# A change to a kernel

A Trainium2 kernel in raw Bass. Each change is traced through the code before it is run; then its result is given, and at the end why.

## The inputs

From the reference program:

~~~python
D_MODEL = 1024
BATCH = 1
SEQ = 256
DEPTH = 2
DEC_BATCH = 8
DEC_SEQ = 1
PAST_LEN = 2048
PAGE_SIZE = 128
N_EVEN = (DEPTH + 1) // 2
N_ODD = DEPTH // 2
GLA_HEADS = 4
GLA_DV = D_MODEL // 2 // GLA_HEADS
GLA_DK = GLA_DV // 2
GLA_KW = GLA_HEADS * GLA_DK
GLA_VW = GLA_HEADS * GLA_DV
GLA_GATE_RANK = 16
GLA_TAU = 16.0
GLA_CHUNK = 16
CONV_CH = D_MODEL // 2
CONV_WIDTH = 31
IN0_SIZES = (GLA_KW, GLA_KW, GLA_VW, GLA_VW, GLA_GATE_RANK, 2 * CONV_CH)
IN0_WIDTH = sum(IN0_SIZES)
MIX0_WIDTH = GLA_VW + CONV_CH
POOL_WINDOWS = (2, 4, 8, 16)
POOL_GROUPS = len(POOL_WINDOWS)
POOL_GC = D_MODEL // POOL_GROUPS
POOL_BUF = max(POOL_WINDOWS) - 1
MOE_GROUPS = 4
MOE_EXPERTS = 4
MOE_TOPK = 2
MOE_FF = 512
ALPHA = (2 * DEPTH) ** 0.25
BETA = (8 * DEPTH) ** -0.25
LN_EPS = 1e-5
kernel_name = "hybrid_gla_conformer_pool_hmoe_step"
~~~

The reference program's inputs, by name, type and shape:

~~~text
x_prompt: float32 [1, 256, 1024]
x_sample: float32 [8, 1, 1024]
state_gla: float32 [1, 8, 4, 64, 128]
state_conv: float32 [1, 8, 30, 512]
state_pool: float32 [1, 8, 15, 1024]
c_prompt: float32 [1, 1024]
c_sample: float32 [8, 1024]
w_ada: float32 [2, 2, 1024, 3072]
b_ada: float32 [2, 2, 3072]
ln_g: float32 [2, 2, 1024]
ln_b: float32 [2, 2, 1024]
w_in_even: float32 [1, 1024, 2576]
w_a2: float32 [1, 16, 256]
b_a: float32 [1, 256]
gla_norm_g: float32 [1, 512]
conv_w: float32 [1, 31, 512]
conv_b: float32 [1, 512]
conv_ln_g: float32 [1, 512]
conv_ln_b: float32 [1, 512]
w_out_even: float32 [1, 1024, 1024]
w_grp_pool: float32 [1, 4, 256, 256]
pool_scale: float32 [1, 1024]
w_out_odd: float32 [1, 1024, 1024]
w_coarse: float32 [2, 1024, 4]
b_coarse: float32 [2, 4]
w_fine: float32 [2, 4, 1024, 4]
b_fine: float32 [2, 4, 4]
w_gate: float32 [2, 4, 4, 1024, 512]
w_up: float32 [2, 4, 4, 1024, 512]
w_down: float32 [2, 4, 4, 512, 1024]
~~~

## The kernel

This version passes the check below. Parts that the changes do not touch are left out, as marked.

~~~python
from contextlib import ExitStack
import numpy as np
import concourse.bass as bass
from concourse import mybir
F32 = mybir.dt.float32
I32 = mybir.dt.int32
ALU = mybir.AluOpType
ACT = mybir.ActivationFunctionType
AX_X = mybir.AxisListType.X
P = 128
D = 1024
KD = D // P
SEQ = 256
NS = 8
T = SEQ + NS
TT = 3
HEADS, DK, DV = 4, 64, 128
TAPS = 31
HIST = TAPS - 1
CC = 4
PBUF = 15
WINDOWS = (2, 4, 8, 16)
EXPERTS = 16
FF = 512
KF = FF // P
C = 64
WIDE = 96
MAXCH = EXPERTS + (2 * T) // C + 1
ALPHA = (2 * 2) ** 0.25
EPS = 1e-5
TAU = 16.0
LEVELS = 7
NONE = 8192.0
FAR = 1e30
ADA_UNITS = 6
V_LNG, V_LNB, V_BA, V_GN, V_CB, V_CLG, V_CLB, V_PS, V_CW = 96, 128, 160, 162, 166, 170, 174, 178, 186
V_ALL = V_CW + TAPS * CC
K_ID, K_ONE, K_TRI = 0, 128, 256
K_MASK = 384
K_IOTA = K_MASK + 8 * 128
K_RCNT = K_IOTA + C
K_SELB = K_RCNT + 4 * SEQ
K_SELP = K_SELB + NS * C
K_SELC = K_SELP + 4 * NS
K_VALID = K_SELC + 2 * NS
K_DESC = K_VALID + TT
K_ALL = K_DESC + 4
U_ADA = [0, 11, 17, 25]
U_IN = 6
U_OE = 23
U_PRE = 31
RING = 6
U_OO = U_PRE + 3 * 16
MOE_BASE = [U_PRE, U_OO + 2]
def shape_constants():
# ... lines 56 to 58 left out
    k[:, K_ONE:K_ONE + P] = 1.0
    k[:, K_TRI:K_TRI + P] = i[:, None] < i[None, :]
    k[:, K_MASK:K_MASK + P] = np.eye(P)
    for lv in range(LEVELS):
        b = 2 ** lv
        s, t = i[:, None] // b, i[None, :] // b
        k[:, K_MASK + P * (lv + 1):K_MASK + P * (lv + 2)] = (t == s + 1) & (s % 2 == 0)
    k[:, K_IOTA:K_IOTA + C] = np.arange(C)
# ... lines 67 to 79 left out
class Steps:
    def __init__(self, eng, sem):
        self.eng, self.sem, self.value, self.done = eng, sem, {}, []
    def __call__(self, ins, signal=None):
        s = self.sem if signal is None else signal
        ins.then_inc(s, 1)
        self.value[s.name] = self.value.get(s.name, 0) + 1
        self.done.append((s, self.value[s.name]))
        return ins
    def sync(self, back=0):
        if len(self.done) > back:
            self.eng.wait_ge(*self.done[-1 - back])
def build(nc, I, O):
    with ExitStack() as ctx:
        def sb(name, shape, dt=F32):
            return ctx.enter_context(nc.sbuf_tensor(name, shape, dt))
        def sem(name):
            return ctx.enter_context(nc.semaphore(name))
        ring = sb("ring", [P, RING, 4096])
        con = sb("con", [P, K_ALL])
        vec = sb("vec", [P, V_ALL])
        x = sb("x", [P, KD, T])
        h = sb("h", [P, KD, T])
        t1 = sb("t1", [P, KD, T])
        t2 = sb("t2", [P, KD, T])
        acc = sb("acc", [P, KD, T])
        htm = sb("htm", [P, TT, D])
        stat = sb("stat", [P, T])
        ada = sb("ada", [P, 4, 24, 9])
        cT = sb("cT", [P, KD * 9 + WIDE - 9])
        wr = sb("wr", [P, 2, KD, 20])
        br = sb("br", [1, 2, 20])
        work = sb("work", [P, 9728])
        used = [0]
        def part(cols, restart=None):
            if restart is not None:
                used[0] = restart
            a = used[0]
            used[0] += cols
            assert used[0] <= 9728, used[0]
            return work[:, a:a + cols]
        q_ = part(2 * T, 0).rearrange("p (a t) -> p a t", t=T)
        k_ = part(2 * T).rearrange("p (a t) -> p a t", t=T)
        v_ = part(4 * T).rearrange("p (a t) -> p a t", t=T)
        g_ = part(4 * T).rearrange("p (a t) -> p a t", t=T)
        sg = part(4 * T).rearrange("p (a t) -> p a t", t=T)
        la = part(2 * T).rearrange("p (a t) -> p a t", t=T)
        la2 = part(2 * T).rearrange("p (a t) -> p a t", t=T)
        glu = part(CC * (HIST + T)).rearrange("p (a t) -> p a t", t=HIST + T)
        bcum = part(2 * SEQ)
        hf, t1f, t2f, af = (b[:, :, :].rearrange("p k t -> p (k t)") for b in (h, t1, t2, acc))
        dE = t1f[:, 0:4 * SEQ]
        qt = hf[:, 0:4 * SEQ].rearrange("p (a t) -> p a t", a=2)
        kt = hf[:, 4 * SEQ:8 * SEQ].rearrange("p (a t) -> p a t", a=2)
        att = t2f[:, 0:HEADS * 3 * P].rearrange("p (h b t) -> p h b t", h=HEADS, b=3)
        kltm = t2f[:, HEADS * (SEQ + P):HEADS * (SEQ + 2 * P)].rearrange("p (a n) -> p a n", a=4)
        vtm = af[:, 0:2 * FF].rearrange("p (a n) -> p a n", a=2)
        vstm = af[:, 2 * FF:3 * FF]
        cs = af[:, 0:2 * D].rearrange("p (a n) -> p a n", a=2)
        conv_prod = part(2 * FF).rearrange("p (a n) -> p a n", a=2)
        wrep = part(FF)
        alr = stat[:, :]
        asmp = part(2 * NS).rearrange("p (a t) -> p a t", a=2)
        gfin = part(2 * DV).rearrange("p (a n) -> p a n", a=2)
        conv_rows = part(FF)
        ysmp = part(CC * NS).rearrange("p (c b) -> p c b", c=CC)
        wa2 = part(SEQ)
        walr = part(KD * 16).rearrange("p (k n) -> p k n", k=KD)
        state = htm[:, 0:2, :].rearrange("p a (b n) -> p (a b) n", n=2 * DV)
        PW = 16 + SEQ
        pa = part(KD * PW, 0).rearrange("p (k t) -> p k t", k=KD)
        pb = part(KD * PW).rearrange("p (k t) -> p k t", k=KD)
        wgrp = part(4 * 2 * SEQ).rearrange("p (g c n) -> p g c n", g=4, c=2)
        pbuf = part(D)
        prow = part(D)
        psmp = part(KD * NS).rearrange("p (k b) -> p k b", k=KD)
        hg = part(KD * C, 0)
        hg_pad = part(WIDE - C)
        sel = part(TT * C)
        sel_pad = part(WIDE - C)
        selw = part(TT * C).rearrange("p (t n) -> p t n", t=TT)
        hot = [part(TT * C).rearrange("p (t n) -> p t n", t=TT) for _ in range(2)]
        sig = part(KF * C).rearrange("p (k n) -> p k n", k=KF)
        hid = part(KF * C)
        hg_x = work[:, 0:KD * C + WIDE - C]
        sel_x = work[:, KD * C + WIDE - C:(KD + TT) * C + 2 * (WIDE - C)]
        ytm = part(D)
        sct = part(T)
# ... lines 168 to 173 left out
        tabf = part(EXPERTS + 1)
        rank = part(TT * EXPERTS).rearrange("p (t n) -> p t n", t=TT)
        prod = part(TT * EXPERTS).rearrange("p (t n) -> p t n", t=TT)
        prod2 = part(TT * EXPERTS).rearrange("p (t n) -> p t n", t=TT)
        small = [part(TT * 4).rearrange("p (t n) -> p t n", t=TT) for _ in range(12)]
        one = [part(TT).rearrange("p (t n) -> p t n", n=1) for _ in range(8)]
        gslot = part(2 * TT)
        wsel = part(2 * TT)
        outb = htm
        tab = [sb(f"chunk_table{l}", [P, EXPERTS + 1], I32) for l in range(2)]
        onef = sb("onef", [P, EXPERTS])
        epsb = sb("epsb", [P, 1])
        rowsA = t2f[:, 0:3 * P].rearrange("p (a n) -> p a n", a=3)
        ident = con[:, K_ID:K_ID + P]
        ones = con[:, K_ONE:K_ONE + P]
        tri = con[:, K_TRI:K_TRI + P]
        iota = con[:, K_IOTA:K_IOTA + C]
        bank = [ctx.enter_context(nc.psum_tensor(f"bank{i}", [P, 512], F32)) for i in range(8)]
        ADA = bank[7]
        s_con, s_rows, s_x, s_c, s_small, s_state, s_hist = map(sem, (
            "constants_in", "vectors_in", "x_in", "c_in", "small_in", "state_in", "history_in"))
        s_mix1 = sem("mixer1_small_in")
        unit_in = [sem(f"slot_filled{i}") for i in range(RING)]
        s_out = sem("stored")
        act_n, dve_n, pool_n = sem("act_steps"), sem("dve_steps"), sem("pool_steps")
        ev = {}
        def E(name):
            if name not in ev:
                ev[name] = sem(name)
            return ev[name]
        def unit_free(eng, u):
            if u >= U_OO:
                eng.wait_ge(E("out1_done"), 4 * (u - U_OO + 1))
            elif u in (U_OE, U_OE + 1):
                eng.wait_ge(E("out0_done"), 4 * (u - U_OE + 1))
            elif U_IN <= u < U_IN + 5:
                eng.wait_ge(E("z_done"), Z_TILES.index((("qk", "ug", "ua", "v", "g")[u - U_IN], 3)) + 1)
            else:
                s = max(i for i in range(4) if U_ADA[i] <= u)
                eng.wait_ge(E("ada_units"), ADA_UNITS * s + u - U_ADA[s] + 1)
        def unit_ready(pe, u):
            pe.wait_ge(unit_in[u % RING], 16 * (u // RING + 1))
        def slot(u, m):
            return ring[:, u % RING, :].rearrange("p (k n) -> p k n", k=m)
        def bcast(ap, shape):
            return ap.broadcast_to(shape)
        w_in = I["w_in_even"][0]
        zcols = {"q": 0, "k": 256, "v": 512, "g": 1024, "alr": 1536, "ua": 1552, "ug": 2064}
        def ksplit(ap):
            return ap.rearrange("(k p) n -> p k n", p=P)
        stream = []
        for s in (0, ):
            stream += [ksplit(I["w_ada"][s // 2, s % 2][:, FF * n:FF * (n + 1)]) for n in range(ADA_UNITS)]
        stream += [ksplit(w_in[:, a:a + FF]) for a in (0, zcols["ug"], zcols["ua"], zcols["v"], zcols["g"])]
        for s in (1, 2):
            stream += [ksplit(I["w_ada"][s // 2, s % 2][:, FF * n:FF * (n + 1)]) for n in range(ADA_UNITS)]
        stream += [ksplit(I["w_out_even"][0][:, FF * n:FF * (n + 1)]) for n in range(2)]
        stream += [ksplit(I["w_ada"][1, 1][:, FF * n:FF * (n + 1)]) for n in range(ADA_UNITS)]
        assert len(stream) == U_PRE
        M = [{n: sem(f"{n}{l}") for n in (
            "table_ready", "hot_ready", "sel_ready", "hot_weighted", "selw_ready", "gather_done", "selwt_done",
# ... lines 235 to 237 left out
        VEC_ROWS = []
# ... lines 239 to 245 left out
        N_ROWS, N_SMALL, N_ROUTE, N_HIST = len(VEC_ROWS), 8, 14, 2
        Z_TILES = ([("alr", 0)] + [("qk", n) for n in range(4)] + [("la", n) for n in range(2)]
                   + [(nm, n) for nm in ("ug", "ua", "v", "g") for n in range(4)])
        Z_BY = ["d" if nm in ("la", "ua") else "a" for nm, _ in Z_TILES]
        Z_COUNT = {w: Z_BY.count(w) for w in "ad"}
        def z_free(eng, i):
            eng.wait_ge(E("z_copied_" + Z_BY[i]), Z_BY[:i + 1].count(Z_BY[i]))
        block = ctx.enter_context(nc.Block())
        @block.sync
        def _(sp):
            sp.dma_start(con[:, :], I["shape_constants"]).then_inc(s_con, 16)
            sp.dma_start(cs[0:1, 0, :], I["c_prompt"]).then_inc(s_c, 16)
            sp.dma_start(cs[1:9, 0, :], I["c_sample"]).then_inc(s_c, 16)
            sp.wait_ge(s_rows, 16 * N_ROWS)
            sp.wait_ge(s_x, 32)
            for u, src in enumerate(stream):
                if u >= RING:
                    unit_free(sp, u - RING)
                sp.dma_start(ring[:, u % RING, :].rearrange("p (k n) -> p k n", k=KD), src)\
                    .then_inc(unit_in[u % RING], 16)
            def expert_unit(l, i, e1):
                name = ("w_gate", "w_up", "w_down")[i]
                w = I[name][l].rearrange("g e d f -> (g e) d f")[e1]
                if not isinstance(e1, int):
                    w = w.rearrange("a d f -> (a d) f")
                return w.rearrange("(k p) n -> p k n", p=P)
            def fill_first_two(l, free):
                for n in range(RING):
                    free[n]()
                    u = MOE_BASE[l] + n
                    sp.dma_start(slot(u, KD if n % 3 < 2 else KF), expert_unit(l, n % 3, n // 3))\
                        .then_inc(unit_in[u % RING], 16)
            def fill_rest(l):
                sp.wait_ge(M[l]["table_ready"], 1)
                with sp.Fori(1, EXPERTS // 2) as ep:
                    for j in range(2):
                        e = sp.snap(2 * ep + j)
                        chunks = sp.value_load(tab[l][0:1, bass.ds(e - 1, 1)], min_val=1, max_val=MAXCH)
                        for i in range(3):
                            u = MOE_BASE[l] + 3 * j + i
                            sp.wait_ge(M[l]["gateup_done" if i < 2 else "down_done"], chunks)
                            sp.dma_start(slot(u, KD if i < 2 else KF), expert_unit(l, i, bass.ds(e, 1)))\
                                .then_inc(unit_in[u % RING], 16)
            fill_first_two(0, [lambda n=n: unit_free(sp, U_PRE + n - RING) for n in range(RING)])
            fill_rest(0)
            chunks14 = sp.value_load(tab[0][0:1, EXPERTS - 1:EXPERTS], min_val=1, max_val=MAXCH)
            chunks15 = sp.value_load(tab[0][0:1, EXPERTS:EXPERTS + 1], min_val=1, max_val=MAXCH)
            for n in range(2):
                u = U_OO + n
                sp.wait_ge(M[0]["gateup_done"], chunks14)
                sp.dma_start(slot(u, KD), ksplit(I["w_out_odd"][0][:, FF * n:FF * (n + 1)]))\
                    .then_inc(unit_in[u % RING], 16)
            fill_first_two(1, [lambda: sp.wait_ge(M[0]["down_done"], chunks14),
                               lambda: sp.wait_ge(M[0]["gateup_done"], chunks15),
                               lambda: sp.wait_ge(M[0]["gateup_done"], chunks15),
                               lambda: sp.wait_ge(M[0]["down_done"], chunks15),
                               lambda: unit_free(sp, U_OO),
                               lambda: unit_free(sp, U_OO + 1)])
            fill_rest(1)
        @block.tensor
        def _(pe):
            mm, tr = nc.tensor.matmul, nc.tensor.transpose
            def ada_unit(s, n):
                u = U_ADA[s] + n
                if n == 0:
                    pe.wait_ge(E("cT_ready"), 1)
                    if s:
                        pe.wait_ge(E("ada_copied"), s)
                unit_ready(pe, u)
                w = slot(u, KD)
                for m in range(4):
                    for k in range(KD):
                        c0 = 9 * (4 * n + m)
                        last = mm(ADA[:, c0:c0 + WIDE], w[:, k, P * m:P * (m + 1)], cT[:, 9 * k:9 * k + WIDE],
                                  start=(k == 0), stop=(k == KD - 1))
                last.then_inc(E("ada_units"), 1)
            def column_sums(name, src, dst):
                n = len(src)
                for i in range(n):
                    last = mm(dst, ones, src[i], start=(i == 0), stop=(i == n - 1))
                last.then_inc(E(name), 1)
            def layer_norm_sums(idx):
                pe.wait_ge(E("ln_r"), idx + 1)
                column_sums("ln_sum", [t1[:, k, :] for k in range(KD)], bank[0][:, 0:T])
                pe.wait_ge(E("ln_sq"), idx + 1)
                column_sums("ln_var", [t2[:, k, :] for k in range(KD)], bank[1][:, 0:T])
            def token_major(use, src):
                pe.wait_ge(E("tm_src"), use + 1)
                for t in range(TT):
                    n = min(P, T - t * P)
                    for hf in range(2):
                        b = bank[2 * t + hf]
                        for m in range(4):
                            last = tr(b[0:n, P * m:P * (m + 1)], src[:, 4 * hf + m, t * P:t * P + n], ident)
                        last.then_inc(E("tm_tr"), 1)
            def routing(l):
                for t in range(TT):
                    n = min(P, T - t * P)
                    o = bank[6][0:n, 20 * t:20 * t + 20]
                    for k in range(KD):
                        mm(o, h[:, k, t * P:t * P + n], wr[:, l, k, :], start=(k == 0), stop=False)
                    last = mm(o, ones[0:1, 0:n], br[0:1, l, :], start=False, stop=True)
                last.then_inc(E("route_logits"), 1)
            def ranks(l):
                pe.wait_ge(E("route_mask"), l + 1)
                for t in range(TT + 1):
                    o = bank[7][:, EXPERTS * t:EXPERTS * (t + 1)]
                    n = min(t + 1, TT)
                    for i in range(n):
                        last = mm(o, tri if i == t else ones, mask[:, i, :], start=(i == 0), stop=(i == n - 1))
                last.then_inc(E("route_ranks"), 1)
            def moe(l):
                m = M[l]
                G, GU, YT, ST, SC = bank[0], bank[1], (bank[3], bank[4]), bank[5], (bank[6], bank[7])
                def gather():
                    for f in range(KD):
                        n = min(WIDE, 512 - C * f)
                        for t in range(TT):
                            last = mm(G[:, C * f:C * f + n], htm[:, t, P * f:P * (f + 1)], sel_x[:, C * t:C * t + n],
                                      start=(t == 0), stop=(t == TT - 1))
                    last.then_inc(m["gather_done"], 1)
                def scatter_ready(g1):
                    pe.wait_ge(m["yt_copied_a"], g1)
                    pe.wait_ge(m["yt_copied_d"], g1)
                    pe.wait_ge(m["sct_copied"], g1)
                def scatter(f, adds):
                    pe.wait_ge(m["scatter_adds"], adds[f])
                    mm(SC[f % 2][:, 0:T], ytm[0:C, P * f:P * (f + 1)], sct[0:C, :],
                       start=True, stop=True).then_inc(m["scatter_products"], 1)
                def adds_before(g):
                    return [pe.snap((g + 1) * KD + max(f - 1, 0)) for f in range(KD)]
# ... lines 377 to 384 left out
                with pe.Fori(0, EXPERTS // 2) as ep:
                    for j in range(2):
# ... lines 387 to 391 left out
                        with pe.Fori(lo, hi) as g:
# ... lines 393 to 397 left out
                            for i, w in enumerate((wg, wu)):
                                pe.wait_ge(unit_in[(u + i) % RING], filled[i])
                                for f in range(KF):
                                    c0 = C * (KF * i + f)
                                    n = min(WIDE, 512 - c0)
                                    for k in range(KD):
# ... lines 404 to 452 left out
            for i, (name, n) in enumerate(Z_TILES):
# ... lines 454 to 456 left out
                else:
                    pe.wait_ge(E("x_copied"), KD)
                    pe.wait_ge(E("cT_ready"), 1)
                if name == "alr":
                    pe.wait_ge(s_small, 16 * N_SMALL)
# ... lines 462 to 553 left out
            for c in range(CC):
                last = tr(bank[5][0:HIST + NS, P * c:P * (c + 1)], glu[:, c, SEQ:HIST + T], ident)
            last.then_inc(E("conv_rows_tr"), 1)
            o_flat = t1[:, 0:4, :].rearrange("p a t -> p (a t)")
            sq_flat = t2[:, 0:4, :].rearrange("p a t -> p (a t)")
            OW = 4 * T // 3
            for i in range(3):
                last = mm(bank[i][:, 0:OW], ones, o_flat[:, OW * i:OW * (i + 1)], start=True, stop=True)
            last.then_inc(E("on_sum"), 1)
            pe.wait_ge(E("on_sq"), 1)
            for i in range(3):
                last = mm(bank[i][:, 0:OW], ones, sq_flat[:, OW * i:OW * (i + 1)], start=True, stop=True)
            last.then_inc(E("on_var"), 1)
            pe.wait_ge(E("cn_r"), 1)
            column_sums("cn_sum", [t1[:, 4 + c, :] for c in range(CC)], bank[3][:, 0:T])
            pe.wait_ge(E("cn_sq"), 1)
            column_sums("cn_var", [t2[:, 4 + c, :] for c in range(CC)], bank[4][:, 0:T])
            def projection(name, u, src):
                for m in range(KD):
                    if m >= 4:
                        pe.wait_ge(E(name + "_taken"), m - 3)
                    if m % 4 == 0:
                        unit_ready(pe, u + m // 4)
                    w = slot(u + m // 4, KD)
                    for k in range(KD):
                        last = mm(bank[m % 4][:, 0:T], w[:, k, P * (m % 4):P * (m % 4 + 1)], src[:, k, :],
                                  start=(k == 0), stop=(k == KD - 1))
                    last.then_inc(E(name + "_done"), 1)
            pe.wait_ge(E("out0_src"), 1)
            projection("out0", U_OE, acc)
            for n in range(3):
                ada_unit(3, n)
            pe.wait_ge(E("ln_r"), 1)
            layer_norm_sums(0)
            for n in range(3, ADA_UNITS):
                ada_unit(3, n)
            pe.wait_ge(s_mix1, 16 * N_ROUTE)
            pe.wait_ge(E("tm_src"), 1)
            routing(0)
            token_major(0, h)
            pe.wait_ge(E("ada_copied"), 4)
            ranks(0)
            pe.wait_ge(E("rank_copied"), 1)
# ... lines 597 to 600 left out
            for k in range(KD):
                last = tr(bank[4 + k // 4][0:PBUF + NS, P * (k % 4):P * (k % 4 + 1)], h[:, k, SEQ - PBUF:T], ident)
            last.then_inc(E("pool_rows_tr"), 1)
            for k in range(KD):
                last = mm(bank[6][:, NS * k:NS * (k + 1)], pbuf[0:NS * PBUF, P * k:P * (k + 1)],
                          con[0:NS * PBUF, K_SELP + NS * (k // 2):K_SELP + NS * (k // 2 + 1)], start=True, stop=True)
            last.then_inc(E("pool_hist_done"), 1)
            pe.wait_ge(E("pooled"), 1)
            for m in range(KD):
                g, hf = m // 2, m % 2
                if m >= 4:
                    pe.wait_ge(E("grp_copied"), m - 3)
                for c in range(2):
                    last = mm(bank[m % 4][:, 0:T], wgrp[:, g, c, P * hf:P * (hf + 1)], t1[:, 2 * g + c, :],
                              start=(c == 0), stop=(c == 1))
                last.then_inc(E("grp_done"), 1)
            pe.wait_ge(E("grp_copied"), KD)
            projection("out1", U_OO, t2)
            layer_norm_sums(2)
            pe.wait_ge(E("tm_src"), 2)
            routing(1)
            token_major(1, h)
            ranks(1)
            pe.wait_ge(E("rank_copied"), 2)
            moe(1)
            layer_norm_sums(3)
            token_major(2, x)
        @block.scalar
        def _(act):
            fn = nc.scalar.activation
            A = Steps(act, act_n)
            def copy(dst, src, signal=None, scale=1.0):
                return A(fn(dst, src, ACT.Copy, scale=scale), signal)
            for _, r, c, src in VEC_ROWS:
                act.dma_start(rowsA[r:r + src.shape[0], c, :], src).then_inc(s_rows, 16)
            act.dma_start(htm[:, 0:2, :], I["x_prompt"][0].rearrange("(t p) d -> p t d", p=P)).then_inc(s_x, 16)
            act.wait_ge(E("htm_zeroed"), 1)
            act.dma_start(htm[0:NS, 2, :], I["x_sample"][:, 0, :]).then_inc(s_x, 16)
            act.wait_ge(s_c, 32)
            A(fn(cs[0:9, 1, :], cs[0:9, 0, :], ACT.Sigmoid), E("c_sig"))
            for k in range(KD):
                act.wait_ge(E("x_tr"), k + 1)
                copy(x[:, k, :], bank[k % 4][:, 0:T], E("x_copied"))
            for i, (name, n) in enumerate(Z_TILES):
                if name == "v" and n == 0:
                    act.wait_ge(E("la_abs"), 1)
                    A(fn(la2, la2, ACT.Exp, scale=-1.0))
                    A.sync()
                    A(fn(la2, la2, ACT.Ln, bias=onef[:, 0:1]), E("la_ln"))
                if Z_BY[i] != "a":
                    continue
                act.wait_ge(E("z_done"), i + 1)
                b = bank[i % 6]
                if name == "alr":
                    copy(alr[0:16, :], b[0:16, 0:T], E("z_copied_a"))
                elif name == "qk" and n < 2:
                    copy(q_[:, n, :], b[:, 0:T], E("z_copied_a"), scale=DK ** -0.5)
                elif name == "qk":
                    copy(k_[:, n - 2, :], b[:, 0:T], E("z_copied_a"))
                elif name == "ug":
                    A(fn(sg[:, n, :], b[:, 0:T], ACT.Sigmoid), E("z_copied_a"))
                elif name == "v":
                    copy(v_[:, n, :], b[:, 0:T], E("z_copied_a"))
                else:
                    z_free(act, Z_TILES.index(("ua", n)))
                    A(fn(sg[:, n, :], b[:, 0:T], ACT.Sigmoid))
                    copy(g_[:, n, :], b[:, 0:T], E("z_copied_a"))
            act.wait_ge(E("la_done"), 1)
            A(fn(asmp, la[:, :, SEQ:T], ACT.Exp), E("a_exp"))
            for tt in range(2):
                act.wait_ge(E("v_tr"), tt + 1)
                copy(vtm[:, tt, :], bank[4 + tt][:, :], E("vtm_copied"))
            for s in range(1, LEVELS + 2):
                act.wait_ge(E("level_diff"), s)
                A(fn(dE[:, 2 * SEQ * (s % 2):2 * SEQ * (s % 2 + 1)], dE[:, 2 * SEQ * (s % 2):2 * SEQ * (s % 2 + 1)],
                     ACT.Exp), E("level_exp"))
            act.wait_ge(E("kl_diff"), 1)
            A(fn(dE[:, 0:2 * SEQ], dE[:, 0:2 * SEQ], ACT.Exp), E("kl_exp"))
            act.wait_ge(E("kl_ready"), 1)
            act.wait_ge(E("o_done"), 1)
            for i in range(2):
                copy(t1[:, 2 * i:2 * i + 2, 0:SEQ], bank[i][:, :].rearrange("p (a t) -> p a t", a=2), E("o_copied"))
            act.wait_ge(E("kl_tr"), 1)
            copy(kltm, bank[4][:, :].rearrange("p (a n) -> p a n", a=4), E("kl_copied"))
            act.wait_ge(E("vs_tr"), 1)
            copy(vstm[0:NS, :], bank[5][0:NS, :], E("vs_copied"))
            act.wait_ge(E("gfin_done"), 1)
            copy(gfin, bank[6][:, 0:2 * DV].rearrange("p (a n) -> p a n", a=2), E("gfin_copied"))
            act.wait_ge(E("os_done"), 1)
            for r in range(2):
                copy(t1[:, r:4:2, SEQ:T], bank[4 + r][:, 0:2 * NS].rearrange("p (a t) -> p a t", a=2), E("os_copied"))
            act.wait_ge(E("conv_rows_tr"), 1)
            copy(conv_rows[0:HIST + NS, :], bank[5][0:HIST + NS, :], E("conv_rows_copied"))
            act.wait_ge(E("on_c"), 1)
            A(fn(t2[:, 0:4, :], t1[:, 0:4, :], ACT.Square), E("on_sq"))
# ... lines 696 to 699 left out
            OW = 4 * T // 3
# ... lines 701 to 703 left out
            act.wait_ge(E("cn_var"), 1)
            A(fn(stat[:, :], bank[4][:, 0:T], ACT.Sqrt, scale=1.0 / FF, bias=epsb[:, 0:1]), E("cn_std"))
            act.wait_ge(E("cn_hat"), 1)
            for c in range(CC):
                A(fn(t2[:, 4 + c, :], t1[:, 4 + c, :], ACT.Sigmoid, scale=vec[:, V_CLG + c:V_CLG + c + 1],
                     bias=vec[:, V_CLB + c:V_CLB + c + 1]), E("cn_sig"))
            def layer_norm(idx):
                act.wait_ge(E("ln_c"), idx + 1)
                A(fn(t2[:, :, :], t1[:, :, :], ACT.Square), E("ln_sq"))
                act.wait_ge(E("ln_var"), idx + 1)
                A(fn(stat[:, :], bank[1][:, 0:T], ACT.Sqrt, scale=1.0 / D, bias=epsb[:, 0:1]), E("ln_std"))
            def token_major(use, dst):
                for t in range(TT):
                    n = min(P, T - t * P)
                    act.wait_ge(E("tm_tr"), 6 * use + 2 * t + 1)
                    copy(dst[0:n, t, 0:512], bank[2 * t][0:n, :], E("tm_a"))
            def routing(l):
                act.wait_ge(E("route_logits"), l + 1)
                act.wait_ge(E("logits_zeroed"), l + 1)
                for t in range(TT):
                    n = min(P, T - t * P)
                    copy(lg[0:n, t, :], bank[6][0:n, 20 * t:20 * t + 20])
                A.sync()
                copy(cnt[:, 0:1], con[:, 0:1], E("route_lg"))
                act.wait_ge(E("route_d1"), l + 1)
                A(fn(small[1], small[0], ACT.Exp), E("route_e1"))
                act.wait_ge(E("route_d2"), l + 1)
                A(fn(small[6], small[5], ACT.Exp), E("route_e2"))
            def moe(l):
                m = M[l]
                G, GU, YT = bank[0], bank[1], bank[3]
                flat = lambda ap: ap.rearrange("p k n -> p (k n)")
                act.wait_ge(m["table_ready"], 1)
                total = act.value_load(tab[l][0:1, EXPERTS:EXPERTS + 1], min_val=EXPERTS, max_val=MAXCH)
                act.sem_inc(m["yt_copied_a"], 1)
                act.wait_ge(m["gather_done"], 2)
                fn(hg, G[:, :], ACT.Copy).then_inc(m["hg_copied"], 1)
                with act.Fori(0, total) as g:
                    g1, g3 = act.snap(g + 1), act.snap(g + 3)
                    act.wait_ge(m["gateup_done"], g1)
                    fn(flat(sig), GU[:, 0:KF * C], ACT.Sigmoid).then_inc(m["sig_done"], 1)
                    act.wait_ge(m["gather_done"], g3)
                    fn(hg, G[:, :], ACT.Copy).then_inc(m["hg_copied"], 1)
                    act.wait_ge(m["down_done"], g1)
                    fn(ytm[0:C, 0:512], YT[0:C, :], ACT.Copy).then_inc(m["yt_copied_a"], 1)
            layer_norm(0)
            act.wait_ge(E("mix0_stored"), 1)
            routing(0)
            token_major(0, htm)
            moe(0)
            layer_norm(1)
            act.wait_ge(E("pool_rows_tr"), 1)
            for i in range(2):
                copy(prow[0:PBUF + NS, 512 * i:512 * (i + 1)], bank[4 + i][0:PBUF + NS, :], E("prow_copied"))
            for m in range(KD):
                act.wait_ge(E("grp_done"), m + 1)
                A(fn(t2[:, m, :], bank[m % 4][:, 0:T], ACT.Identity, scale=vec[:, V_PS + m:V_PS + m + 1]),
                  E("grp_copied"))
            layer_norm(2)
            routing(1)
            token_major(1, htm)
            moe(1)
            layer_norm(3)
            token_major(2, outb)
        @block.vector
        def _(dve):
            v = nc.vector
            S = Steps(dve, dve_n)
            def tt(out, a, b, op, signal=None):
                return S(v.tensor_tensor(out, a, b, op), signal)
            def ts(out, a, s1, s2, op0, op1, signal=None):
                return S(v.tensor_scalar(out, a, s1, s2, op0, op1), signal)
            def stt(out, a, s, b, op0, op1, signal=None):
                return S(v.scalar_tensor_tensor(out=out, in0=a, scalar=s, in1=b, op0=op0, op1=op1), signal)
            def one_op(out, a, s1, op, signal=None):
                return S(v.tensor_scalar(out, a, s1, None, op), signal)
            S(v.memset(htm[:, 2, :], 0.0), E("htm_zeroed"))
            S(v.memset(onef[:, :], 1.0))
            S(v.memset(epsb[:, :], EPS), E("small_consts"))
            S(v.memset(glu[:, :, 0:HIST], 0.0))
            dve.wait_ge(E("vec_tr"), 1)
            S(v.tensor_copy(vec[:, :], bank[6][:, 0:V_ALL]))
            dve.wait_ge(s_c, 32)
            dve.wait_ge(E("c_sig"), 1)
            tt(cs[0:9, 0, :], cs[0:9, 0, :], cs[0:9, 1, :], ALU.mult, E("silu_c"))
            dve.wait_ge(E("c_tr"), 1)
            S(v.memset(cT[:, 9 * KD:], 0.0))
            S(v.tensor_copy(cT[:, 0:9 * KD], bank[5][:, 0:9 * KD]), E("cT_ready"))
            def ada_copy(s):
                dve.wait_ge(E("ada_units"), ADA_UNITS * (s + 1))
                S.sync()
                tt(ada[:, s], ADA[:, 0:216].rearrange("p (m n) -> p m n", n=9),
                   vec[:, 24 * s:24 * (s + 1)].unsqueeze(2).broadcast_to([P, 24, 9]), ALU.add, E("ada_copied"))
                S.sync()
                one_op(ada[:, s, KD:3 * KD], ada[:, s, KD:3 * KD], 1.0, ALU.add)
            def modulate(s, signal=None):
                S.sync()
                for k in range(KD):
                    ts(h[:, k, 0:SEQ], x[:, k, 0:SEQ], ada[:, s, KD + k, 0:1], ada[:, s, k, 0:1], ALU.mult, ALU.add)
                tt(h[:, :, SEQ:T], x[:, :, SEQ:T], ada[:, s, KD:2 * KD, 1:9], ALU.mult)
                S.sync()
                tt(h[:, :, SEQ:T], h[:, :, SEQ:T], ada[:, s, 0:KD, 1:9], ALU.add, signal)
                one_op(x[:, :, :], x[:, :, :], ALPHA, ALU.mult)
            def residual(s, m, src, signal=None):
                stt(t1[:, m, 0:SEQ], src[:, 0:SEQ], ada[:, s, 2 * KD + m, 0:1], x[:, m, 0:SEQ], ALU.mult, ALU.add)
                tt(stat[:, NS * m:NS * (m + 1)], src[:, SEQ:T], ada[:, s, 2 * KD + m, 1:9], ALU.mult, signal)
            def residual_samples(signal=None):
                S.sync()
                tt(t1[:, :, SEQ:T], stat[:, 0:NS * KD].rearrange("p (k b) -> p k b", k=KD), x[:, :, SEQ:T],
                   ALU.add, signal)
            def layer_norm(idx):
                dve.wait_ge(E("ln_sum"), idx + 1)
                stt(t1[:, :, :], bank[0][:, 0:T].unsqueeze(1).broadcast_to([P, KD, T]), -1.0 / D, t1[:, :, :],
                    ALU.mult, ALU.add, E("ln_c"))
                dve.wait_ge(E("ln_std"), idx + 1)
                S(v.reciprocal(stat[:, :], stat[:, :]))
                S.sync()
                tt(t1[:, :, :], t1[:, :, :], stat[:, :].unsqueeze(1).broadcast_to([P, KD, T]), ALU.mult)
                S.sync()
                for k in range(KD):
                    ts(x[:, k, :], t1[:, k, :], vec[:, V_LNG + KD * idx + k:V_LNG + KD * idx + k + 1],
                       vec[:, V_LNB + KD * idx + k:V_LNB + KD * idx + k + 1], ALU.mult, ALU.add)
            ada_copy(0)
            dve.wait_ge(E("x_copied"), KD)
            modulate(0, E("h0_ready"))
            for i, (name, n) in enumerate(Z_TILES):
# ... lines 830 to 832 left out
                if name == "la":
                    one_op(la[:, n, :], bank[i % 6][:, 0:T], vec[:, V_BA + n:V_BA + n + 1], ALU.add, E("z_copied_d"))
                    if n == 1:
                        S.sync()
                        one_op(la2, la, -1.0, ALU.mult)
                        S.sync()
                        tt(la2, la2, la, ALU.max, E("la_abs"))
                else:
                    dve.wait_ge(E("z_copied_a"), Z_BY[:Z_TILES.index(("ug", n)) + 1].count("a"))
                    tt(glu[:, n, HIST:HIST + T], bank[i % 6][:, 0:T], sg[:, n, :], ALU.mult, E("z_copied_d"))
# ... lines 843 to 847 left out
            for a in range(2):
                S(v.tensor_tensor_scan(bcum[:, SEQ * a:SEQ * (a + 1)], con[:, K_ONE:K_ONE + 1].broadcast_to([P, SEQ]),
                                       la[:, a, 0:SEQ], 0.0, ALU.mult, ALU.add))
            def tap(j, c):
                return vec[:, V_CW + j * CC + c:V_CW + j * CC + c + 1]
            S.sync()
            for c in range(CC):
                ts(t1[:, 4 + c, 0:SEQ], glu[:, c, 0:SEQ], tap(0, c), vec[:, V_CB + c:V_CB + c + 1], ALU.mult, ALU.add)
            for j in range(1, TAPS):
                for c in range(CC):
# ... lines 858 to 860 left out
            for i in range(2):
                tt(conv_prod[0:4 * HIST, i, :], conv_prod[0:4 * HIST, i, :], wrep[0:4 * HIST, :], ALU.mult,
                   E("hist_prod") if i else None)
            lastw = vec[:, V_CW + HIST * CC:V_CW + HIST * CC + CC].unsqueeze(2).broadcast_to([P, CC, NS])
            tt(ysmp, glu[:, :, HIST + SEQ:HIST + T], lastw, ALU.mult)
            S.sync()
            tt(ysmp, ysmp, vec[:, V_CB:V_CB + CC].unsqueeze(2).broadcast_to([P, CC, NS]), ALU.add)
            dve.wait_ge(E("z_copied_a"), Z_COUNT["a"])
            S(v.memset(epsb[:, :], EPS), E("level_qk"))
            def level_diff(s):
                b2 = 2 ** (s - 1)
                if s >= 3:
                    S.sync()
                view = lambda ap: ap.rearrange("p (m s j) -> p m s j", s=2, j=b2)
                bb, dd = view(bcum), view(dE[:, 2 * SEQ * (s % 2):2 * SEQ * (s % 2 + 1)])
                m = SEQ // b2
                ref = bb[:, :, 0, b2 - 1:b2].broadcast_to([P, m, b2])
                tt(dd[:, :, 1, :], bb[:, :, 1, :], ref, ALU.subtract)
                tt(dd[:, :, 0, :], ref, bb[:, :, 0, :], ALU.subtract, E("level_diff"))
            def level_qk(s):
                dve.wait_ge(E("level_exp"), s)
                if s >= 3:
                    dve.wait_ge(E("level_done"), s - 1)
                ex = dE[:, 2 * SEQ * (s % 2):2 * SEQ * (s % 2 + 1)].rearrange("p (a t) -> p a t", a=2)
                c = slice(SEQ * (s % 2), SEQ * (s % 2 + 1))
                tt(qt[:, :, c], q_[:, :, 0:SEQ], ex, ALU.mult)
                tt(kt[:, :, c], k_[:, :, 0:SEQ], ex, ALU.mult, E("level_qk"))
# ... lines 888 to 932 left out
            OW = 4 * T // 3
# ... lines 934 to 967 left out
            def projected(name, s):
                for m in range(KD):
                    dve.wait_ge(E(name + "_done"), m + 1)
                    residual(s, m, bank[m % 4][:, 0:T], E(name + "_taken"))
                residual_samples(E("ln_r"))
# ... lines 973 to 976 left out
            ada_copy(3)
            def token_major(use, dst):
                for t in range(TT):
                    n = min(P, T - t * P)
                    dve.wait_ge(E("tm_tr"), 6 * use + 2 * t + 2)
                    S(v.tensor_copy(dst[0:n, t, 512:1024], bank[2 * t + 1][0:n, :]), E("tm_d"))
            def first_of(out, eq, top):
                S.sync()
                tt(eq, eq, con[:, K_DESC:K_DESC + 4].unsqueeze(1).broadcast_to([P, TT, 4]), ALU.mult)
                S.sync()
                S(v.tensor_reduce(top, eq, AX_X, ALU.max))
                S.sync()
                tt(out, eq, top.broadcast_to([P, TT, 4]), ALU.is_equal)
# ... lines 990 to 1081 left out
            def moe(l):
                m = M[l]
                GU, YT, ST, SC = bank[1], bank[4], bank[5], (bank[6], bank[7])
                flat = lambda ap: ap.rearrange("p k n -> p (k n)")
                gs = gslot.rearrange("p (i t) -> p i t", i=2)
                def hot_rows():
                    for i in range(2):
                        last = v.tensor_tensor(hot[i], iota.unsqueeze(1).broadcast_to([P, TT, C]),
                                               gs[:, i, :].unsqueeze(2).broadcast_to([P, TT, C]), ALU.is_equal)
                    last.then_inc(m["hot_ready"], 1)
                def move_slots():
                    v.tensor_scalar(gslot, gslot, -float(C), None, ALU.add).then_inc(m["slots_moved"], 1)
                def add(f):
                    return v.tensor_tensor(acc[:, f, :], acc[:, f, :], SC[f % 2][:, 0:T], ALU.add)\
                        .then_inc(m["scatter_adds"], 1)
# ... lines 1097 to 1146 left out
            def moe_and_residual(l):
                moe(l)
                for f in range(KD):
                    residual(2 * l + 1, f, acc[:, f, :])
                residual_samples(E("ln_r"))
# ... lines 1152 to 1194 left out
        def _(pool):
            v = nc.gpsimd
            def store(dst, src):
                stores[0] += 1
                pool.dma_start(dst, src).then_inc(s_out, 16)
            stores = [0]
            pool.dma_start(walr, w_in[:, zcols["alr"]:zcols["alr"] + 16].rearrange("(k p) n -> p k n", p=P))\
# ... lines 1202 to 1271 left out
_INS = ["x_prompt", "x_sample", "state_gla", "state_conv", "state_pool", "c_prompt", "c_sample", "w_ada", "b_ada",
# ... lines 1273 to 1275 left out
_OUTS = [(1, SEQ, D), (NS, 1, D), (1, 1, HEADS, DK, DV), (1, 1, HIST, FF), (1, 1, PBUF, D),
         (1, NS, HEADS, DK, DV), (1, NS, HIST, FF), (1, NS, PBUF, D)]
def kernel(**inputs):
# ... lines 1279 to 1285 left out
    for name, a in arrays.items():
        ins[name[3:]] = nc.dram_tensor(name, a.shape, mybir.dt.from_np(a.dtype), kind="ExternalInput").ap()
    outs = [nc.dram_tensor(f"out_{i}", s, F32, kind="ExternalOutput").ap() for i, s in enumerate(_OUTS)]
# ... lines 1289 to 1292 left out
~~~

## The check

Each version is built for the chip and then run in the instruction-level simulator with its race detector on. The run must end, and the outputs must be finite and agree with the reference within bounds. A version can fail by a data race, a semaphore race, a deadlock, NaN or inf, wrong values, a read of memory that it has not written, or a refusal by the build. The simulator fills memory that was never written with NaN and refuses most reads of bytes that still belong to an earlier tile. The race detector takes semaphore waits and drains, with what follows from them, as order. Queue order serves between TensorE's matmuls and transposes, except in the row-tile case below; on another engine it does not order a compute instruction's write after an earlier compute instruction's read, whatever the distance. It also counts as data races, when nothing orders them, two engines on one PSUM bank and 32-partition quadrant, reads included; two matmuls from different row tiles of one tiling mode into one bank and quadrant; and two Pool instructions in which different Q7 cores both read or both write the same 16 partitions, the cores being counted from each operand's start partition. A wait on an engine's compute instruction covers its earlier compute instructions. Most reads of SBUF or PSUM bytes last written under another tensor's name are refused, padding included.

## Change 1, to the kernel above

~~~diff
--- before.py
+++ after.py
@@ -106,17 +106,18 @@
         htm = sb("htm", [P, TT, D])
         stat = sb("stat", [P, T])
         ada = sb("ada", [P, 4, 24, 9])
-        cT = sb("cT", [P, KD * 9 + WIDE - 9])
+        cT = sb("cT", [P, KD, 32])
+        ada_rows = sb("ada_rows", [P, 2 * P])
         wr = sb("wr", [P, 2, KD, 20])
         br = sb("br", [1, 2, 20])
-        work = sb("work", [P, 9728])
+        work = sb("work", [P, 9280])
         used = [0]
         def part(cols, restart=None):
             if restart is not None:
                 used[0] = restart
             a = used[0]
             used[0] += cols
-            assert used[0] <= 9728, used[0]
+            assert used[0] <= 9280, used[0]
             return work[:, a:a + cols]
         q_ = part(2 * T, 0).rearrange("p (a t) -> p a t", t=T)
         k_ = part(2 * T).rearrange("p (a t) -> p a t", t=T)
@@ -141,7 +142,7 @@
         alr = stat[:, :]
         asmp = part(2 * NS).rearrange("p (a t) -> p a t", a=2)
         gfin = part(2 * DV).rearrange("p (a n) -> p a n", a=2)
-        conv_rows = part(FF)
+        conv_rows = conv_prod[:, 0, :]
         ysmp = part(CC * NS).rearrange("p (c b) -> p c b", c=CC)
         wa2 = part(SEQ)
         walr = part(KD * 16).rearrange("p (k n) -> p k n", k=KD)
@@ -189,7 +190,7 @@
         tri = con[:, K_TRI:K_TRI + P]
         iota = con[:, K_IOTA:K_IOTA + C]
         bank = [ctx.enter_context(nc.psum_tensor(f"bank{i}", [P, 512], F32)) for i in range(8)]
-        ADA = bank[7]
+        ADA, ADA_ROWS, ADA_W = bank[7], bank[6], 41
         s_con, s_rows, s_x, s_c, s_small, s_state, s_hist = map(sem, (
             "constants_in", "vectors_in", "x_in", "c_in", "small_in", "state_in", "history_in"))
         s_mix1 = sem("mixer1_small_in")
@@ -306,19 +307,35 @@
         def _(pe):
             mm, tr = nc.tensor.matmul, nc.tensor.transpose
             def ada_unit(s, n):
-                u = U_ADA[s] + n
-                if n == 0:
+                u, i = U_ADA[s] + n, ADA_UNITS * s + n
+                if i == 0:
                     pe.wait_ge(E("cT_ready"), 1)
-                    if s:
-                        pe.wait_ge(E("ada_copied"), s)
+                if i >= 2:
+                    pe.wait_ge(E("ada_rows_copied"), i - 1)
                 unit_ready(pe, u)
                 w = slot(u, KD)
-                for m in range(4):
-                    for k in range(KD):
-                        c0 = 9 * (4 * n + m)
-                        last = mm(ADA[:, c0:c0 + WIDE], w[:, k, P * m:P * (m + 1)], cT[:, 9 * k:9 * k + WIDE],
-                                  start=(k == 0), stop=(k == KD - 1))
+                for k in range(KD):
+                    for hf in range(2):
+                        r = 64 * (i % 2) + 32 * hf
+                        last = mm(ADA_ROWS[r:r + 32, 0:2 * P], cT[:, k, :], w[:, k, 2 * P * hf:2 * P * (hf + 1)],
+                                  start=(k == 0), stop=(k == KD - 1), tile_position=(0, r))
                 last.then_inc(E("ada_units"), 1)
+                if n:
+                    ada_columns(s, n - 1)
+                if n == ADA_UNITS - 1:
+                    ada_columns(s, n)
+            def ada_columns(s, n):
+                i = ADA_UNITS * s + n
+                if s and n == 0:
+                    pe.wait_ge(E("ada_copied"), s)
+                pe.wait_ge(E("ada_rows_copied"), i + 1)
+                if i:
+                    pe.wait_ge(E("ada_tr"), i)
+                r = slice(64 * (i % 2), 64 * (i % 2) + ADA_W)
+                for b in range(2):
+                    c0 = ADA_W * (2 * n + b)
+                    last = tr(ADA[:, c0:c0 + ADA_W], ada_rows[r, P * b:P * (b + 1)], ident[r, r])
+                last.then_inc(E("ada_tr"), 1)
             def column_sums(name, src, dst):
                 n = len(src)
                 for i in range(n):
@@ -631,6 +648,13 @@
             A = Steps(act, act_n)
             def copy(dst, src, signal=None, scale=1.0):
                 return A(fn(dst, src, ACT.Copy, scale=scale), signal)
+            def ada_unit(s, n):
+                i = ADA_UNITS * s + n
+                r = slice(64 * (i % 2), 64 * (i % 2) + 64)
+                act.wait_ge(E("ada_units"), i + 1)
+                if i >= 2:
+                    act.wait_ge(E("ada_tr"), i - 1)
+                copy(ada_rows[r, :], ADA_ROWS[r, 0:2 * P], E("ada_rows_copied"))
             for _, r, c, src in VEC_ROWS:
                 act.dma_start(rowsA[r:r + src.shape[0], c, :], src).then_inc(s_rows, 16)
             act.dma_start(htm[:, 0:2, :], I["x_prompt"][0].rearrange("(t p) d -> p t d", p=P)).then_inc(s_x, 16)
@@ -641,6 +665,8 @@
             for k in range(KD):
                 act.wait_ge(E("x_tr"), k + 1)
                 copy(x[:, k, :], bank[k % 4][:, 0:T], E("x_copied"))
+            for n in range(ADA_UNITS):
+                ada_unit(0, n)
             for i, (name, n) in enumerate(Z_TILES):
                 if name == "v" and n == 0:
                     act.wait_ge(E("la_abs"), 1)
@@ -665,6 +691,8 @@
                     z_free(act, Z_TILES.index(("ua", n)))
                     A(fn(sg[:, n, :], b[:, 0:T], ACT.Sigmoid))
                     copy(g_[:, n, :], b[:, 0:T], E("z_copied_a"))
+            for n in range(ADA_UNITS):
+                ada_unit(1, n)
             act.wait_ge(E("la_done"), 1)
             A(fn(asmp, la[:, :, SEQ:T], ACT.Exp), E("a_exp"))
             for tt in range(2):
@@ -674,6 +702,8 @@
                 act.wait_ge(E("level_diff"), s)
                 A(fn(dE[:, 2 * SEQ * (s % 2):2 * SEQ * (s % 2 + 1)], dE[:, 2 * SEQ * (s % 2):2 * SEQ * (s % 2 + 1)],
                      ACT.Exp), E("level_exp"))
+                if s <= ADA_UNITS:
+                    ada_unit(2, s - 1)
             act.wait_ge(E("kl_diff"), 1)
             A(fn(dE[:, 0:2 * SEQ], dE[:, 0:2 * SEQ], ACT.Exp), E("kl_exp"))
             act.wait_ge(E("kl_ready"), 1)
@@ -746,7 +776,11 @@
                     fn(hg, G[:, :], ACT.Copy).then_inc(m["hg_copied"], 1)
                     act.wait_ge(m["down_done"], g1)
                     fn(ytm[0:C, 0:512], YT[0:C, :], ACT.Copy).then_inc(m["yt_copied_a"], 1)
+            for n in range(3):
+                ada_unit(3, n)
             layer_norm(0)
+            for n in range(3, ADA_UNITS):
+                ada_unit(3, n)
             act.wait_ge(E("mix0_stored"), 1)
             routing(0)
             token_major(0, htm)
@@ -787,13 +821,18 @@
             dve.wait_ge(E("c_sig"), 1)
             tt(cs[0:9, 0, :], cs[0:9, 0, :], cs[0:9, 1, :], ALU.mult, E("silu_c"))
             dve.wait_ge(E("c_tr"), 1)
-            S(v.memset(cT[:, 9 * KD:], 0.0))
-            S(v.tensor_copy(cT[:, 0:9 * KD], bank[5][:, 0:9 * KD]), E("cT_ready"))
+            S(v.memset(cT[:, :, :], 0.0))
+            S.sync()
+            S(v.tensor_copy(cT[:, :, 0:9], bank[5][:, 0:9 * KD].rearrange("p (k n) -> p k n", k=KD)), E("cT_ready"))
             def ada_copy(s):
-                dve.wait_ge(E("ada_units"), ADA_UNITS * (s + 1))
-                S.sync()
-                tt(ada[:, s], ADA[:, 0:216].rearrange("p (m n) -> p m n", n=9),
-                   vec[:, 24 * s:24 * (s + 1)].unsqueeze(2).broadcast_to([P, 24, 9]), ALU.add, E("ada_copied"))
+                dve.wait_ge(E("ada_tr"), ADA_UNITS * (s + 1))
+                S.sync()
+                for hf in range(2):
+                    src = ADA[:, 0:ADA_W * 2 * ADA_UNITS].rearrange("p (n b w) -> p n b w", n=ADA_UNITS, b=2)
+                    dst = ada[:, s].rearrange("p (n h b) w -> p h n b w", h=2, b=2)
+                    add = vec[:, 24 * s:24 * (s + 1)].rearrange("p (n h b) -> p h n b", h=2, b=2)
+                    tt(dst[:, hf], src[:, :, :, 32 * hf:32 * hf + 9], add[:, hf].unsqueeze(3).broadcast_to([P, ADA_UNITS, 2, 9]),
+                       ALU.add, E("ada_copied") if hf else None)
                 S.sync()
                 one_op(ada[:, s, KD:3 * KD], ada[:, s, KD:3 * KD], 1.0, ALU.add)
             def modulate(s, signal=None):
~~~

### Trace

1. Hunks in order.
   - Buffers: `cT` becomes `[P, KD, 32]`, `ada_rows` `[P, 256]` is new, `work` shrinks from 9728 to 9280, and `conv_rows` becomes `conv_prod[:, 0, :]`.
   - PSUM: `ADA_ROWS = bank[6]` and `ADA_W = 41` are new; `ADA` stays `bank[7]`.
   - PE: `ada_unit` writes 32-row strips of bank 6, and `ada_columns` transposes `ada_rows` into bank 7. Semaphores are `ada_units`, `ada_rows_copied`, `ada_tr` and `ada_copied`.
   - ACT: a helper `ada_unit` copies 64 rows of bank 6 to `ada_rows`. It is called after the x copies, after the Z loop, in the level loop for s<=6, and around `layer_norm(0)`.
   - DVE: `cT` is cleared then filled, and `ada_copy` takes two halves out of bank 7.

2. Space. Mixer 0 columns: q, k, v, g, sg, la, la2 total 528+528+1056+1056+1056+528+528 = 5280. `glu` 1176 gives 6456, `bcum` 6968, `conv_prod` 7992, `wrep` 8504, `asmp` 8520, `gfin` 8776, `ysmp` 8808, `wa2` 9064, `walr` 9192. That is under 9280. Mixer 1 ends at 2176+2176+2048+1024+1024+64 = 8512. The SBUF change per partition is 97+256-448 = -95 words, so the total shrinks.

3. Matmul operands. The stationary operand is `cT[:, k, :]`, 128x32, and the moving one is 128x256, so the output is 32x256. For i=0, r is 0 and 32; for i=1, r is 64 and 96. `tile_position=(0, r)` matches the output's start partition, as the Trainium skill on TensorE asks for column tiles. Every matmul uses row tile 0, so no two row tiles meet in bank 6. Is the interleaving of hf inside k harmful to `start`? The PSUM page says `first_mm` clears bank x quadrants written; hf=0 and hf=1 are in different quadrants, so each sum of eight survives.

4. Initial values. `memset(cT[:, :, :], 0.0)`, `S.sync()`, then the copy of columns 0:9 with `cT_ready`. The sync orders the overlapping writes. Columns 9:32 are zero, so all 32 rows of each strip are finite, and the 64-row ACT copy reads only written bytes. The source `bank[5][:, 0:72]` viewed as (8, 9) matches the old flat order.

5. Double buffering by hand.
   - Unit 0: waits `cT_ready`, writes quadrants 0 and 1.
   - Unit 1: writes quadrants 2 and 3 while ACT may read 0 and 1, which are different quadrants.
   - Unit 2: PE waits `ada_rows_copied` 1, so copy 0 is done.
   - Unit 23: waits 22, so copy 21 (same half) is done.
   - ACT copy i waits `ada_tr` i-1, meaning transposes of units 0..i-2 are complete, before it overwrites that half of `ada_rows`.
   - `ada_columns` i waits `ada_rows_copied` i+1, so its rows exist.

6. Row tiles in bank 7. Even units transpose partitions 0:41 and odd units 64:105. These are different row tiles writing the same bank and all quadrants. Could they overlap? `if i: pe.wait_ge(E("ada_tr"), i)` holds unit i until all i earlier units have finished their transposes. The two transposes of one unit share a row tile. Closed. `ident[r, r]` is a 41x41 identity starting on the same partition as the data. The last output is columns 451:492, inside 512.

7. Layout. Unit n holds columns m = 4n + 2hf + b, because w is split at 256*hf + 128*b. The transpose puts hf at offset 32*hf inside the 41-wide group 2n+b. `ada_copy` reads `32*hf:32*hf+9`, whose last slice 32:41 fits, and `(n h b)` for both `dst` and `add` gives the same m. Each operand has three free dims, within the DVE's three 3-D patterns; only one is in PSUM. Only hf=1 increments `ada_copied`, and it covers hf=0. The later `one_op` has a sync before it.

8. Reuse of bank 7. `ada_columns(s, 0)` waits `ada_copied` s, so DVE's read of set s-1 is finished. DVE waits `ada_tr` 6(s+1): 6, 12, 18, 24, all transposes of the set. Ranks wait `ada_copied` 4.

9. Reuse of bank 6. The `vec` copy from bank 6 precedes `cT_ready` on DVE, so unit 0 cannot collide with it. The final unit of each set calls `ada_columns(s, 5)`, which waits the set's last ACT copy before PE moves on; this covers `gfin` after set 2 and `route_logits` after set 3. Level and history matmuls are in omitted lines; their banks cannot be settled.

10. Deadlock. ACT serves set 0 after all `x_tr` waits; the PE position of the x transposes is omitted. For set 3 the PE prints units 0..2, `ln_r`, `layer_norm_sums(0)`, units 3..5, and ACT prints the same order. PE unit 2 needs copies 18 and 19, which need only `ada_units` and `ada_tr` counts already reached. For set 2, ACT copies unit s-1 after level s's exp. Whether PE issues unit s-1 no later than it needs exp s+1 lies in omitted lines. The ring's release still counts one `ada_units` per unit, so `unit_free` is unchanged.

11. `conv_rows` over `conv_prod[:, 0, :]`. ACT writes it after `conv_rows_tr`. Could PE still be reading history products? The history result must reach the sample columns before `cn_r`, and the printed lines from `conv_rows_tr` to the `cn_r` wait hold no history matmul. The history matmuls therefore precede `conv_rows_tr`, whose wait covers them, and through `hist_prod` the DVE multiplies too. Closed.

12. The store of `conv_rows` is a second question. Its new columns 6968:7480 overlap `pbuf` at 6400:7424 and `prow` at 7424:8448, where the old 8776:9288 overlapped nothing of mixer 1. `prow` is written long after `mix0_stored`, which ACT awaits before routing. The `pbuf` load comes from an omitted queue; whether it waits for the store is not visible.

13. Weighing. Every printed count, shape and quadrant agrees. The riskiest new access is the odd-unit transpose into bank 7 from another row tile, closed by `pe.wait_ge(E("ada_tr"), i)`. What remains are omitted orders: the `pbuf` load against the `conv_rows` store, then PE placement against ACT's new copies. The forecast is a pass, with a data race as the chief alternative.

Verdict before the run: it passes the check (chance of passing: 69 in 100).

### Result

The version passed the check. It also gave the right result on a Trainium2 chip.

## Why change 1 passed

A near version failed with a data race:

~~~text
PsumBankConflict: PSUM bank conflict (core 0): PE WRITE(bank7) and the earlier PE WRITE(bank7) both use PSUM bank 7, partitions 0-31, and nothing orders them: the earlier instruction is PE instruction #69 and engine PE is only synchronized with PE instructions through #67. PSUM collision: two Tensor Engine matmuls from different row tiles (stationary operands at SBUF partitions 0 and 64, tiling mode 64x128) write the same PSUM bank quadrant (partitions 0-127 and 0-127) without ordering. The PE array runs different row tiles of one tiling mode concurrently; on trn2 this is NRT error 1004 (PSUM_COLLISION) at 4 or more fp32 columns per matmul and silently wrong sums at 1-2 columns.
[cut]
~~~

From that version to this one (the hunks that bear on the fault; 6 others are left out):

~~~diff
--- before.py
+++ after.py
@@ -330,4 +330,6 @@
                     pe.wait_ge(E("ada_copied"), s)
                 pe.wait_ge(E("ada_rows_copied"), i + 1)
+                if i:
+                    pe.wait_ge(E("ada_tr"), i)
                 r = slice(64 * (i % 2), 64 * (i % 2) + ADA_W)
                 for b in range(2):
~~~

The riskiest spot is bank 7. `ada_columns` transposes `ada_rows` from partitions 0:41 for even units and 64:105 for odd ones, and every output lands in all quadrants of bank 7.

The message states the rule: different row tiles of one tiling mode run concurrently and may not write one bank and quadrant unordered. The PSUM page of the Trainium skill agrees that two TensorE writes from different row tiles of one tiling mode into one bank and quadrant raise the collision error. The check's own description names row tiles as the exception to TensorE queue order being enough.

In the near version, `pe.wait_ge(E("ada_rows_copied"), i + 1)` stood alone. ACT's copy for an odd unit 1 had waited only for `ada_units` 2, whose matmuls are issued before unit 0's transposes. That wait therefore proves nothing about those transposes. The message fits: stationary operands at partitions 0 and 64, mode 64x128, with the earlier write #69 and PE synchronised only through #67. The pair is likely a transpose of unit 0 and one of unit 1, since the message names no source line.

The version that passed adds `if i: pe.wait_ge(E("ada_tr"), i)`. Each unit's second transpose increments `ada_tr`, so unit i starts after all i earlier units have completed. The two transposes inside a unit share a row tile, so queue order serves between them.

The matmuls of `ada_unit` into bank 6 all use `tile_position=(0, r)`, which is row tile 0, so they need no such wait.

The trace in hindsight. The forecast was right. Step 6 decided it: it asked whether the even and odd transposes can overlap and closed this with the `ada_tr` wait, the line whose absence failed the near version. Steps 9, 10 and 12 leaned partly on left-out lines: the banks of the level and history matmuls, the PE placement of the x transposes and of set 2's units, and the `pbuf` load against the store of `conv_rows`. Step 11 inferred the place of the history matmuls from what the printed stretch lacks. The pass settles that the checker finds no race or deadlock in these places, and the separate chip run gave the right result.

To carry over. When a change alternates TensorE operands between start partitions such as 0 and 64 in one tiling mode while writing one PSUM bank and quadrant, look for a wait from which the earlier TensorE instruction's completion follows, or an explicit drain. A wait on another engine's copy counts only if the earlier write's completion follows from what that engine had waited for by the time it issued the copy.
